# A change to a kernel

A Trainium2 kernel in raw Bass. Each change is traced through the code before it is run; then its result is given, and at the end why.

## The inputs

From the reference program:

~~~python
D_MODEL = 1024
BATCH = 1
SEQ = 256
DEPTH = 1
CHUNK = 64
Q_BLOCK = 128
RMS_EPS = 1e-6
ROPE_THETA = 10000.0
MAX_STREAM_OFFSET_CHUNKS = 512
DA_HEADS = 8
DA_HEAD_DIM = 64
DA_QK_WIDTH = DA_HEADS * 2 * DA_HEAD_DIM
DA_V_DIM = 2 * DA_HEAD_DIM
DA_V_WIDTH = DA_HEADS * DA_V_DIM
MLA_HEADS = 8
MLA_Q_RANK = 384
MLA_KV_RANK = 256
MLA_NOPE_DIM = 128
MLA_ROPE_DIM = 64
MLA_V_DIM = 128
MLA_QK_DIM = MLA_NOPE_DIM + MLA_ROPE_DIM
MLA_V_WIDTH = MLA_HEADS * MLA_V_DIM
IN_SPLITS = (DA_QK_WIDTH, DA_QK_WIDTH, DA_V_WIDTH, MLA_Q_RANK, MLA_KV_RANK, MLA_ROPE_DIM,
             D_MODEL, D_MODEL)
IN_COLS = sum(IN_SPLITS)
D_FF = ((8 * D_MODEL // 3 + 255) // 256) * 256
RET_HEADS = 8
RET_QK_DIM = 64
RET_V_DIM = 128
DSA_HEADS = 8
DSA_HEAD_DIM = 64
DSA_KV_LATENT = 128
IDX_HEADS = 8
IDX_DIM = 64
IDX_TOPK = 256
N_BUCKETS = 32
MAX_DISTANCE = 128
N_GROUPS = 4
EXPERTS_PER_GROUP = 4
N_EXPERTS = N_GROUPS * EXPERTS_PER_GROUP
EXPERT_FF = 256
EXPERT_TOPK = 2
MOE_BLOCK = 4096
def setup_inputs(seed=0):
    out = dict(first_inputs(seed))
    for name, value in second_inputs(seed + 1).items():
        if name != "x":
            out[name + "_2"] = value
    return out
def setup_inputs(seed=0):
    import zlib
    import numpy as np
    out = dict(_drawn_inputs(seed))
    spreads = {}
    factors = {'q_a_norm': 6.802,
     'kv_a_norm': 4.676,
     'b_ada_2': 8.0,
     'norm_mix_g_2': 5.597,
     'ret_gn_g_2': 8.0,
     'dsa_kv_norm_g_2': 8.0,
     'rel_bias_2': 6.849,
     'b_gate_2': 8.0,
     'norm_ffn_g_2': 5.275,
     'b_group_router_2': 8.0,
     'b_expert_router_2': 8.0}
    for name, (base, spread) in spreads.items():
        noise = np.random.default_rng([zlib.crc32(name.encode()), seed]).standard_normal(out[name].shape)
        drawn = base * np.exp(spread * noise) if base else spread * noise
        out[name] = __import__('jax').numpy.asarray(drawn.astype(out[name].dtype))
    for name, factor in factors.items():
        out[name] = (out[name] * factor).astype(out[name].dtype)
    return out
~~~

## The kernel

This version passes the check below. Parts that the changes do not touch are left out, as marked.

~~~python
from contextlib import ExitStack
import numpy as np
import concourse.bass as bass
from concourse import mybir
F32 = mybir.dt.float32
F32R = mybir.dt.float32r
I32 = mybir.dt.int32
ALU = mybir.AluOpType
ACT = mybir.ActivationFunctionType
AX = mybir.AxisListType
P = 128
D = 1024
S = 256
NT = S // P
DK = D // P
CHUNK = 64
HEADS = 8
W = 512
UK = 2
UW = UK * W
NSLOT = 4
LEAD = 3
# ... lines 23 to 28 left out
QR, KVR, ROPE, NOPE = 384, 256, 64, 128
MLA_QK = NOPE + ROPE
C_W = QR + KVR + ROPE
QKV_W = 3 * D
DFF = 2816
EW = 256
N_FFN = DFF // EW
N_EXP = 16
# ... lines 37 to 63 left out
def shape_constants():
# ... lines 65 to 74 left out
    half = np.arange(32, dtype=np.float32)
# ... lines 76 to 91 left out
    one_hot = (bucket[None, :] == np.arange(BUCKETS)[:, None]).astype(np.float32)
    return c, one_hot
# ... lines 94 to 100 stand in the diff
    order += [(f"jn{n}", DK, "act") for n in range(9)]
    order += [(f"gt{n}", DK, "dve") for n in range(4)]
    order += [("ro0", DK, "dve"), ("ro1", DK, "dve"), ("do0", DK // 2, "dve"), ("do1", DK // 2, "dve")]
    order += [("xo0", DK, "dve"), ("xo1", DK, "dve")]
    order += [("MOE", 6 * N_EXP, None)]
    blocks, number, unit, count = {}, 0, 0, {"act": 0, "dve": 0}
    names = []
    for name, nk, engine in order:
# ... lines 109 to 112 left out
        units = -(-nk // UK)
# ... lines 114 to 119 left out
def plan_turns():
    order = [(f"x1.{g}", "dve") for g in range(4)]
# ... lines 122 to 163 left out
    turns, count, names = {}, {"act": 0, "dve": 0}, []
# ... lines 165 to 169 left out
BLOCKS, BLOCK_NAMES, N_UNITS = plan_blocks()
TURNS, TURN_NAMES = plan_turns()
class Counted:
    def __init__(self, engine, done):
        self.engine, self.done, self.n, self.shift = engine, done, 0, 0
# ... lines 175 to 182 left out
def two_blocks(nc, ins, consts, one_hot_d, small_d, lambda_d, router_d, rel_rows, out):
    ctx = ExitStack()
    with ctx:
# ... lines 186 to 195 left out
        a_hi = sb("a_hi", [P, DK, S], F32R)
        a_lo = sb("a_lo", [P, DK, S], F32R)
# ... lines 198 to 221 left out
        lin = psum("lin", [P, 4, W])
# ... lines 223 to 231 left out
        xn, _ = carve(0, NT, D)
# ... lines 233 to 237 left out
        kvb = [qkv[:, t, 0:2 * D] for t in range(NT)]
# ... lines 239 to 241 left out
        gate1 = mod[:, 2 * D:6 * D].rearrange("p (t n) -> p t n", t=NT)
        zz, bt1 = carve(0, NT, IN2_W)
        rt_t, bt2 = carve(bt1, 4, 2 * S)
        gate2, bt3 = carve(bt2, NT, 2 * D)
# ... lines 246 to 284 left out
        used = sem("units_used")
        evac = {"act": sem("blocks_evacuated_by_act"), "dve": sem("blocks_evacuated_by_dve")}
        turned = sem("turn_bank_filled")
        freed = {"act": sem("turn_bank_freed_by_act"), "dve": sem("turn_bank_freed_by_dve")}
# ... lines 289 to 300 left out
        merged = sem("merged_rows_ready")
# ... lines 302 to 314 left out
        xn_ready = sem("normalised_rows_ready")
# ... lines 316 to 340 left out
        first_rows = sem("sums_of_first_token_block")
# ... lines 342 to 373 left out
        def _(sp):
# ... lines 375 to 412 left out
            def load_mlp(name, n, moe):
# ... lines 414 to 416 left out
                pairs = (n - 3) // 2
# ... lines 418 to 476 left out
        def _(pool):
# ... lines 478 to 498 left out
            def norm_job(name):
                number, at, width, eps, n, n_act, n_dve, tokens = jobs[name]
                source = stat[:, at:at + tokens]
                if name.startswith("ret"):
                    pool.wait_ge(var_dve, n_dve)
                    source = stat[:, at + 1:at + 4:2]
                else:
                    pool.wait_ge(sq_act, n_act)
                    if n > tokens:
                        step(pool.tensor_tensor(st("ms", 2, 1), stat[:, at:at + 1], stat[:, at + 1:at + 2], ALU.add))
                        source = st("ms", 2, 1)
# ... lines 510 to 580 left out
        def _(act):
            split_at = [0]
            unit_at = [0]
            sq_at = [0]
            def split(u, shift=0, looped=False):
                s = u % NSLOT
                act.wait_ge(landed[s], 16 * (u // NSLOT + 1) + shift * 4)
                if u >= NSLOT or looped:
                    act.wait_ge(used, u - NSLOT + 1 + shift)
                act.activation(w_hi[:, s, :], raw[:, s, :], ACT.Copy).then_inc(hi_ready, 1)
            def split_to(n):
                while split_at[0] < min(n, N_UNITS):
                    split(split_at[0])
                    split_at[0] += 1
            def fill(n, until=None):
                end = unit_at[0] + n if until is None else BLOCKS[until][1] + BLOCKS[until][2]
                while unit_at[0] < end:
                    split_to(unit_at[0] + LEAD + 1)
                    unit_at[0] += 1
                    for name in BLOCK_NAMES:
                        if BLOCKS[name][1] + BLOCKS[name][2] == unit_at[0]:
                            if BLOCKS[name][3] == "act":
                                evacuate(name)
                            elif name[:2] == "gt":
                                gate_tanh(name)
            def evacuate(name):
# ... lines 607 to 613 stand in the diff
                        i = act.activation(gate1[:, t, c:c + W], lin[:, bank + t, :], ACT.Tanh,
                                           scale=st("half_r", t, 1))
# ... lines 616 to 621 stand in the diff
                        w = LOADS[name][2]
                        i = act.activation(zz[:, t, n * W:n * W + w], lin[:, bank + t, 0:w], ACT.Copy)
                i.then_inc(evac["act"], 1)
            def gate_tanh(name):
                n = int(name[2:])
                act.wait_ge(evac["dve"], BLOCKS[name][4])
                g = gate2[:, :, n * W:(n + 1) * W]
                act.activation(g, g, ACT.Tanh, scale=0.5).then_inc(tanh_ready, 1)
            def block_loop(first, pairs, target, scale=lambda t: 1.0, start=None):
                number, u0, units, _, _ = BLOCKS[first]
                assert u0 + LEAD <= split_at[0] <= u0 + 4 and unit_at[0] == u0
                def pair(i, looped):
                    for j in range(2):
                        for k in range(4):
                            u = u0 + LEAD + 4 * j + k
                            if looped or u >= split_at[0]:
                                split(u, i * 8, looped)
                            if start is not None and not looped:
                                start(4 * j + k)
                        act.wait_ge(used, i * 8 + (u0 + 4 * j + 4))
                        act.nop()
                        bank = 2 * ((number + j) % 2)
                        for t in range(NT):
                            e = act.activation(target[:, t, bass.ds(i * (2 * W) + j * W, W)],
                                               lin[:, bank + t, :], ACT.Copy, scale=scale(t))
                        e.then_inc(evac["act"], 1)
                pair(0, False)
                with act.Fori(1, pairs) as i:
                    pair(i, True)
                split_at[0] = u0 + LEAD + 8 * pairs
                unit_at[0] += 8 * pairs
            def bank_of(name):
                return turn[:, TURNS[name][0] % 2, :]
            def turned_hi(name, hi, k0, nk, scale=1.0):
# ... lines 656 to 666 stand in the diff
                for dst, src, scale in targets:
                    i = act.activation(dst, src, ACT.Copy, scale=scale)
                i.then_inc(freed["act"], 1)
            def squares(name, sources):
                for a, src in enumerate(sources):
# ... lines 672 to 675 left out
                    act.activation(act_junk[:, 0:n], src, ACT.Square, accum_out=ss(name, a)).then_inc(sq_act, 1)
            def exps(n, comps):
# ... lines 678 to 680 left out
                for j in range(comps):
                    for t in range(NT):
# ... lines 683 to 685 left out
                        if comps == 2:
                            src = sco[:, j, c]
                        elif n < 2 * HEADS:
                            src = sco[:, n % 2, c]
                        else:
                            src = dst
# ... lines 692 to 751 left out
            scale = MLA_QK ** -0.5
# ... lines 753 to 758 left out
            for i in range(HEADS + 2):
# ... lines 760 to 763 left out
                fill(MLA_FILL[i])
                if 1 <= i <= HEADS:
# ... lines 766 to 779 stand in the diff
            rows_hi("x2", 0)
            split_to(u_next + 4)
            squares("wo.1", [lin[:, b + 1, :] for b in banks])
            unit_at[0] = u_next
# ... lines 784 to 786 left out
            def silu_step(scale, u_end, shift=0):
                act.wait_ge(used, u_end + shift)
                for t in range(NT):
                    act.activation(act_s[:, t, :], lin[:, t, 0:EW], ACT.Silu, scale=scale(t)).then_inc(silud, 1)
            def mlp(name, label, n, scale=lambda t: 1.0):
                u = BLOCKS[name][1]
                turn0 = TURNS[f"{label}0"][0]
                assert split_at[0] in (u + LEAD, u + 4)
                split_to(u + 6)
                silu_step(scale, u + 4)
                split_to(u + 4 + LEAD)
                u += 4
                def one(e, u, last=False, shift=0, shift_e=0):
                    act.wait_ge(turned, turn0 + e + 1 + shift_e)
                    act.activation(b_hi[:, 0:2, :], turn[:, 0, :].rearrange("p (k n) -> p k n", k=2), ACT.Copy)\
                        .then_inc(turn_hi, 1)
                    for j in range(1 if last else 6):
                        if j == 3:
                            silu_step(scale, u + 4, shift)
                        if u + LEAD + j < N_UNITS:
                            split(u + LEAD + j, shift)
                one(0, u)
                u += 6
                pairs = (n - 3) // 2
                with act.Fori(0, pairs) as i:
                    for j in range(2):
                        one(1 + j, u + 6 * j, False, i * 12, i * 2)
                u += 12 * pairs
                for e in range(1 + 2 * pairs, n):
                    one(e, u, e == n - 1)
                    u += 2 if e == n - 1 else 6
                split_at[0] = min(u + LEAD - 1, N_UNITS)
# ... lines 819 to 825 stand in the diff
            squares("ffn.1", y_bank[1])
            act.wait_ge(x_ready, NT + 1)
            squares("u.0", [x[:, 0, :]])
            split_to(u_next + LEAD)
# ... lines 830 to 836 left out
            act.wait_ge(evac["act"], BLOCKS["jn7"][4])
# ... lines 838 to 841 left out
            for t in range(NT):
                act.activation(gate2[:, t, 0:D], zz[:, t, RG:RG + D], ACT.Tanh, scale=0.5).then_inc(tanh_ready, 1)
# ... lines 844 to 876 left out
            for i in range(HEADS + 2):
# ... lines 878 to 880 left out
                if 1 <= i <= HEADS:
# ... lines 882 to 890 stand in the diff
            act.wait_ge(x_ready, 2 * NT + 1)
            squares("v.0", [x[:, 0, :]])
            split_to(u_next + LEAD)
            rows_hi("v", 0)
# ... lines 895 to 900 left out
            act.activation(mix[0:20, 0:S], sco[0:20, 0, 0:S], ACT.Copy).then_inc(routed_out, 1)
# ... lines 902 to 910 left out
        def _(dve):
            split_at = [0]
            unit_at = [0]
# ... lines 914 to 919 left out
            def split_to(n):
                while split_at[0] < min(n, N_UNITS):
                    split(split_at[0])
                    split_at[0] += 1
            def fill(n, until=None):
                end = unit_at[0] + n if until is None else BLOCKS[until][1] + BLOCKS[until][2]
                while unit_at[0] < end:
                    split_to(unit_at[0] + LEAD + 1)
                    unit_at[0] += 1
                    for name in BLOCK_NAMES:
                        if BLOCKS[name][1] + BLOCKS[name][2] == unit_at[0] and BLOCKS[name][3] == "dve":
                            evacuate(name)
            def evacuate(name):
                number, u0, units, _, _ = BLOCKS[name]
                dve.wait_ge(used, u0 + units)
                bank = 2 * (number % 2)
                kind = name.rstrip("0123456789")
# ... lines 937 to 947 stand in the diff
                        i = dve.tensor_tensor(gate2[:, t, c], lin[:, bank + t, :], bias, ALU.add)
                    i.then_inc(done, 1)
                elif kind in ("pa", "ro"):
                    gate = gate1 if kind == "pa" else gate2
                    if kind == "ro":
                        dve.wait_ge(tanh_ready, NT + 4)
                    for t in range(NT):
                        i = dve.scalar_tensor_tensor(out=gate[:, t, c], in0=gate[:, t, c], scalar=1.0,
                                                     in1=lin[:, bank + t, :], op0=ALU.add, op1=ALU.mult)
# ... lines 957 to 975 stand in the diff
                dve.wait_ge(freed["act"], TURNS["ad5"][2])
                step(dve.tensor_tensor(tmp[:, 0, :], lin[:, bank + t, :], mod[:, 2 * D + n * W:2 * D + (n + 1) * W],
# ... lines 978 to 981 left out
                else:
                    i.then_inc(done, 1)
            def ada_part(g0, i, k):
# ... lines 985 to 987 left out
                dve.wait_ge(ada_in[k % n_s], i * (16 * DK // n_s) + (before + 16 * (k // n_s + 1)))
                if k:
                    dve.wait_ge(ada_done, i * DK + (g0 * DK + k))
                acc = mod[:, bass.ds(i * D + g0 * D, D)]
                dve.scalar_tensor_tensor(out=acc, in0=slots[k % n_s], scalar=c_col[:, k:k + 1], in1=acc,
                                         op0=ALU.mult, op1=ALU.add).then_inc(ada_done, 1)
            def block_loop(first, pairs, beside=None, start=None):
                u0 = BLOCKS[first][1]
                assert u0 + LEAD <= split_at[0] <= u0 + 4 and unit_at[0] == u0
                for k in range(8):
                    if u0 + LEAD + k >= split_at[0]:
                        split(u0 + LEAD + k)
                    if start is not None:
                        start(k)
                with dve.Fori(1, pairs) as i:
                    for k in range(8):
                        split(u0 + LEAD + k, i * 8)
                        if beside is not None:
                            beside(i - 1, k)
                split_at[0] = u0 + LEAD + 8 * pairs
                unit_at[0] += 8 * pairs
            def bank_of(name):
                return turn[:, TURNS[name][0] % 2, :]
            turn_pairs = [0]
            def turned_lo(name, hi, lo, k0, nk, scale=None):
                turn_pairs[0] += 1
                dve.wait_ge(turn_hi, turn_pairs[0])
                src = bank_of(name)[:, 0:nk * S].rearrange("p (k n) -> p k n", k=nk)
                up = hi[:, k0:k0 + nk, :].bitcast(F32)
                if scale is None:
                    i = dve.tensor_tensor(lo[:, k0:k0 + nk, :], src, up, ALU.subtract)
                else:
                    flat = "p k n -> p (k n)"
                    i = dve.scalar_tensor_tensor(out=lo[:, k0:k0 + nk, :].rearrange(flat), in0=src.rearrange(flat),
# ... lines 1022 to 1034 stand in the diff
                rotate(dve, step, tmp, v, trig[:, 0, t, :], trig[:, 1, t, :], trig[:, 2, t, :], groups)
            def row_maxima(n, comps):
# ... lines 1037 to 1047 left out
            def head_scaled(name, n, dst, width):
# ... lines 1049 to 1054 left out
                i.then_inc(freed["dve"], 1)
# ... lines 1056 to 1090 left out
            half, two, whole = mix[:, 0:64], mix[:, 64:128], mix[:, 0:128]
# ... lines 1092 to 1149 left out
            for i in range(HEADS + 2):
# ... lines 1151 to 1172 left out
                if i >= 2:
# ... lines 1174 to 1180 left out
                    j.then_inc(freed["dve"], 1)
                fill(DA_FILL[i][2])
                if i in (6, 7):
                    t = i - 6
                    dve.wait_ge(evac["act"], BLOCKS["uq2"][4])
                    v = qb[:, t, :].rearrange("p (h n) -> p h n", h=HEADS)[:, :, NOPE:MLA_QK]
                    rotate1(v.rearrange("p h (a n) -> p h a n", a=2), t, HEADS)
                    if t == 1:
                        dve.nop().then_inc(roped, 1)
            for g in range(4):
                turned_lo(f"oa.{g}", a_hi, a_lo, 2 * g, 2)
            for i in range(HEADS + 2):
# ... lines 1193 to 1196 left out
                    head_scaled(f"mo{i - 2}", HEADS + i - 2, lambda t: head_out[:, t, i - 2, :], P)
                if i < HEADS:
# ... lines 1199 to 1207 stand in the diff
            dve.wait_ge(rows_in[1], 16)
            dve.wait_ge(rows_in[2], 32)
            banks = [2 * (BLOCKS[f"wo{n}"][0] % 2) for n in range(2)]
            def wo_rows(t):
                weighted(t, [lin[:, b + t, :] for b in banks], rows[:, 1, :], "wo")
# ... lines 1213 to 1219 stand in the diff
            split_to(u_next + 4)
            dve.wait_ge(used, u_next)
            wo_rows(1)
            rows_lo("x2", 1)
            dve.wait_ge(xn_ready, 2 * NT)
            unit_at[0] = u_next
            for counted in (evac["dve"], evac["dve"], rows_used, rows_used):
                dve.nop().then_inc(counted, 1)
            def hidden(e, gate):
                dve.wait_ge(silud, 2 * e)
                for t in range(NT):
                    i = dve.scalar_tensor_tensor(out=hid[:, t, :], in0=act_s[:, t, :], scalar=gate(t),
                                                 in1=lin[:, t, EW:2 * EW], op0=ALU.mult, op1=ALU.mult)
                i.then_inc(hid_ready, 1)
            def mlp(name, n, e0, gated, beside=None, late=None):
                u = BLOCKS[name][1]
                pairs0 = turn_pairs[0]
                def gate_of(e):
                    if not gated:
                        return lambda t: rstd("x2", t)
                    if isinstance(e, int):
# ... lines 1241 to 1248 stand in the diff
                    dve.wait_ge(turn_hi, pairs0 + e + 1 + shift_e)
                    dve.tensor_tensor(b_lo[:, 0:2, :], turn[:, 0, :].rearrange("p (k n) -> p k n", k=2),
                                      b_hi[:, 0:2, :].bitcast(F32), ALU.subtract).then_inc(freed["dve"], 1)
# ... lines 1252 to 1262 left out
                pairs = (n - 3) // 2
# ... lines 1264 to 1276 left out
            wait_norm("x2")
            def gain_u():
                dve.wait_ge(freed["act"], TURNS["ad3"][2])
                dve.wait_ge(pool_rows_in[0], 16)
# ... lines 1281 to 1287 stand in the diff
            dve.wait_ge(x_ready, NT + 1)
            step(gained(0, mod[:, D:2 * D]))
            dve.wait_ge(used, u_next)
# ... lines 1291 to 1299 left out
            for counted in (rows_used, rows_used):
                dve.nop().then_inc(counted, 1)
# ... lines 1302 to 1385 left out
            for i in range(HEADS + 2):
                fill(DSA_FILL[i])
                if i < HEADS:
# ... lines 1389 to 1393 left out
                    dve.scalar_tensor_tensor(out=probs[:, h, 0, :], in0=sco[:, h, 0:SC_W], scalar=64 ** -0.5,
                                             in1=probs[:, h, 1, :], op0=ALU.mult, op1=ALU.add).then_inc(copied, 1)
# ... lines 1396 to 1399 left out
                                lambda t: zz[:, t, DQ + 64 * (i - 2):DQ + 64 * (i - 1)], 64)
                if i < HEADS:
# ... lines 1402 to 1410 stand in the diff
                                          in1=rows[:, 0, :], op0=ALU.add, op1=ALU.mult))
            fill(0, "xo0")
# ... lines 1413 to 1419 stand in the diff
                    rows_lo("v", 0)
                    split_to(u_next + 4)
                    dve.wait_ge(used, u_next)
# ... lines 1423 to 1427 left out
            dve.nop().then_inc(evac["dve"], 1)
# ... lines 1429 to 1466 left out
            dve.tensor_tensor(route_y, v2, v1, ALU.subtract).then_inc(route_in, 1)
# ... lines 1468 to 1477 left out
            step.mark(dve.tensor_tensor(per(r_em, 16), per(r_em, 16), over(route_y, 16), ALU.mult))
            step.wait()
# ... lines 1480 to 1486 stand in the diff
                weighted(t, y_bank[t], mod[:, 5 * D:6 * D])
                step.wait()
                dve.tensor_tensor(x[:, t, :], x[:, t, :], xn[:, t, :], ALU.add).then_inc(x_ready, 1)
            dve.wait_ge(x_ready, 4 * NT)
            dve.wait_ge(rows_in[1], 32)
            for t in range(NT):
                wait_norm(f"fin.{t}")
                dve.scalar_tensor_tensor(out=xn[:, t, :], in0=x[:, t, :], scalar=rstd("fin", t), in1=rows[:, 1, :],
                                         op0=ALU.mult, op1=ALU.mult).then_inc(xn_ready, 1)
        @block.tensor
        def _(pe):
            turn_at = [0]
            unit_at = [0]
# ... lines 1500 to 1503 left out
            def bank_free(name):
                number = BLOCKS[name][0]
                if number >= 2:
                    before = BLOCKS[BLOCK_NAMES[number - 2]]
                    pe.wait_ge(evac[before[3]], before[4])
            def left(name):
                kind = name.rstrip("0123456789")
# ... lines 1511 to 1513 left out
            def product_unit(name, part, shift=0, first=None, tokens=(0, 1)):
                number, u0, units, _, _ = BLOCKS[name]
# ... lines 1516 to 1523 left out
                for k in range(min(UK, nk_all - part * UK)):
                    kt = part * UK + k
                    start, stop = kt == 0, kt == nk_all - 1
                    for t in tokens:
                        c = slice(t * P, (t + 1) * P)
                        i = three(lin[:, 2 * (number % 2) + t, 0:width], hi[:, k0 + kt, c], lo[:, k0 + kt, c],
                                  wh[:, k, 0:width], wl[:, k, 0:width], start, stop)
# ... lines 1531 to 1547 stand in the diff
                    for name in BLOCK_NAMES:
                        _, u0, units, _, _ = BLOCKS[name]
                        if u0 <= unit_at[0] < u0 + units:
                            if unit_at[0] == u0:
# ... lines 1552 to 1562 stand in the diff
                    for j in range(2):
# ... lines 1564 to 1570 stand in the diff
                turn_at[0] += 1
                if number >= 2:
                    _, engine, count = TURNS[TURN_NAMES[number - 2]]
                    pe.wait_ge(freed[engine], count)
                return turn[:, number % 2, :]
            def turn_all(name, sources):
                b = turn_bank(name)
                at = 0
                for src in sources:
                    n, m = src.shape[-1], src.shape[0]
                    i = pe.transpose(b[0:n, at:at + m], src, ident[0:m, 0:m])
                    at += m
                i.then_inc(turned, 1)
            def turn_rows(label, source, n_k=DK):
# ... lines 1585 to 1596 stand in the diff
            def col(v, k, n=P):
                return v[:, k * n:(k + 1) * n]
            def scores(bank, q, k):
# ... lines 1600 to 1608 left out
            def ada_sums(n0, n1):
                pe.wait_ge(ada_done, DK * ((n1 + 1) // 2))
                for n in range(n0, n1):
# ... lines 1612 to 1621 stand in the diff
            def turn_qk(h):
                turn_all(f"qk{h}", [qkv[:, t, c + h * P:c + (h + 1) * P] for c in (0, D) for t in range(NT)])
# ... lines 1624 to 1627 left out
            for i in range(HEADS + 2):
# ... lines 1629 to 1631 left out
                if i < HEADS:
                    pe.wait_ge(freed["act"], TURNS[f"qk{i}"][2])
# ... lines 1634 to 1645 left out
                if i >= 2:
                    h = i - 2
                    pe.wait_ge(freed["act"], TURNS[f"dap{h}"][2])
                    weigh(f"dao{h}", probs_t[:, h % 2, :], [va[t][:, h * P:(h + 1) * P] for t in range(NT)], P)
                fill(DA_FILL[i][2])
            ada_sums(0, 4)
# ... lines 1652 to 1658 stand in the diff
            turn_all("kr", [lat[:, t, QR + KVR:C_W] for t in range(NT)])
            pairs_freed("oa.3")
# ... lines 1661 to 1665 left out
            for i in range(HEADS + 2):
                if i + 2 < HEADS:
                    turn_mq(i + 2)
                if i < HEADS:
                    n = HEADS + i
                    pe.wait_ge(freed["act"], TURNS[f"mq{i}"][2])
# ... lines 1672 to 1683 left out
                if i >= 2:
                    h = i - 2
                    pe.wait_ge(freed["act"], TURNS[f"mp{h}"][2])
                    weigh(f"mo{h}", probs_t[:, h % 2, :], [kvb[t][:, 2 * P * h + P:2 * P * (h + 1)] for t in range(NT)],
                          P)
# ... lines 1689 to 1706 stand in the diff
                    for half in range(2):
                        pe.wait_ge(lo_ready, u + 2 * half + 2 + shift)
                        s = (u + 2 * half) % NSLOT
                        for k in range(4):
                            kt = 4 * half + k
# ... lines 1712 to 1716 left out
                        i.then_inc(used, 2)
                def first_gate_up(u):
                    for t in range(NT):
                        for half in range(2):
                            pe.wait_ge(lo_ready, u + 2 * half + 2)
                            s = (u + 2 * half) % NSLOT
                            for k in range(4):
                                kt = 4 * half + k
                                c = slice(t * P, (t + 1) * P)
                                rh, rl = (v[:, s:s + 2, k * EW:(k + 1) * EW] for v in (w_hi, w_lo))
# ... lines 1727 to 1736 stand in the diff
                    pe.wait_ge(freed["dve"], freed0 + e)
                    pe.wait_ge(lo_ready, u + 2)
                    for t in range(NT):
                        c = slice(t * P, (t + 1) * P)
                        for k in range(2):
# ... lines 1742 to 1746 left out
                            if t == 1:
                                i.then_inc(used, 1)
                        if t == 0:
                            i.then_inc(first_rows, 1)
                def turn_hidden(e, shift_e=0):
                    pe.wait_ge(hid_ready, hid0 + e + 1 + shift_e)
# ... lines 1753 to 1776 left out
                pairs = (n - 3) // 2
# ... lines 1778 to 1794 left out
            def banks_free(last):
                for engine in ("act", "dve"):
                    done = [BLOCKS[n][4] for n in BLOCK_NAMES if BLOCKS[n][3] == engine
                            and BLOCKS[n][1] <= BLOCKS[last][1]]
                    pe.wait_ge(evac[engine], max(done))
# ... lines 1800 to 1813 stand in the diff
            pe.wait_ge(lat_ready, 3 * NT)
            turn_all("lt", [zz[:, t, DKV:DKV + P] for t in range(NT)])
            pe.wait_ge(freed["act"], TURNS["lt"][2])
# ... lines 1817 to 1826 left out
            pe.wait_ge(freed["act"], TURNS["lat"][2])
            turn_all("dt4", [probs_t[:, t, 0:P] for t in range(NT)] + [zz[:, t, DKV:DKV + P] for t in range(NT)])
            for i in range(HEADS + 1):
                if i < HEADS:
                    pe.wait_ge(freed["act"], TURNS[f"rt{i // 2}"][2])
# ... lines 1832 to 1854 left out
            for i in range(HEADS + 2):
# ... lines 1856 to 1867 left out
                if i >= 2:
                    h = i - 2
                    pe.wait_ge(freed["act"], TURNS[f"dsp{h}"][2])
                    weigh(f"dso{h}", probs_t[:, h % 2, :], [dv[:, t, :] for t in range(NT)], 64)
# ... lines 1872 to 1904 stand in the diff
            "w_gate_2", "b_gate_2", "w_o_2", "norm_ffn_g_2", "w_exp_gate_2", "w_exp_up_2", "w_exp_down_2",
            "norm_final_g_2"]
def kernel(**inputs):
# ... lines 1908 to 1922 left out
    for name, value in [(n, a[n]) for n in _WEIGHTS] + list(packed.items()):
        arrays[f"in_{name}_dram"] = value
        aps[name] = nc.dram_tensor(f"in_{name}_dram", value.shape, mybir.dt.from_np(value.dtype),
                                   kind="ExternalInput").ap()
# ... lines 1927 to 1932 left out
~~~

## The check

Each version is built for the chip and then run in the instruction-level simulator with its race detector on. The run must end, and the outputs must be finite and agree with the reference within bounds. A version can fail by a data race, a semaphore race, a deadlock, NaN or inf, wrong values, a read of memory that it has not written, or a refusal by the build. The simulator fills memory that was never written with NaN and refuses most reads of bytes that still belong to an earlier tile.

## Change 1, to the kernel above

~~~diff
--- before.py
+++ after.py
@@ -94,7 +94,7 @@
 def plan_blocks():
     order = [(f"in{n}", DK, "act") for n in range(11)]
     order += [(f"uq{n}", QR // P, "act") for n in range(3)]
-    order += [(f"ukv{n}", KVR // P, "dve") for n in range(4)]
+    order += [(f"ukv{n}", KVR // P, "act") for n in range(4)]
     order += [("in11", DK, "act")]
     order += [(f"{n}", DK, "dve") for n in ("pa0", "pa1", "pb0", "pb1", "wo0", "wo1")]
     order += [("FFN", 6 * N_FFN, None)]
@@ -607,7 +607,8 @@
                 number, u0, units, _, _ = BLOCKS[name]
                 act.wait_ge(used, u0 + units)
                 bank = 2 * (number % 2)
-                kind, n = name[:2], int(name[2:])
+                kind = name.rstrip("0123456789")
+                n = int(name[len(kind):])
                 for t in range(NT):
                     if kind == "in" and n >= 8:
                         c = (n - 8) * W
@@ -616,6 +617,8 @@
                     elif kind == "in":
                         c, w = (n - 6) * W, IN1[n][1]
                         i = act.activation(lat[:, t, c:c + w], lin[:, bank + t, 0:w], ACT.Copy, scale=rstd("x1", t))
+                    elif kind == "ukv":
+                        i = act.activation(kvb[t][:, n * W:(n + 1) * W], lin[:, bank + t, :], ACT.Copy)
                     elif kind == "uq":
                         i = act.activation(qb[:, t, n * W:(n + 1) * W], lin[:, bank + t, :], ACT.Copy)
                     else:
@@ -656,11 +659,11 @@
                 act.wait_ge(turned, TURNS[name][0] + 1)
                 src = bank_of(name)[:, 0:nk * S].rearrange("p (k n) -> p k n", k=nk)
                 act.activation(hi[:, k0:k0 + nk, :], src, ACT.Copy, scale=scale).then_inc(turn_hi, 1)
-            def rows_hi(label, t):
+            def rows_hi(label, t, scale=1.0):
                 for g in (2 * t, 2 * t + 1):
                     act.wait_ge(turned, TURNS[f"{label}.{g}"][0] + 1)
                     act.activation(a_hi[:, 4 * (g % 2):4 * (g % 2) + 4, t * P:(t + 1) * P],
-                                   bank_of(f"{label}.{g}").rearrange("p (k n) -> p k n", k=4), ACT.Copy)\
+                                   bank_of(f"{label}.{g}").rearrange("p (k n) -> p k n", k=4), ACT.Copy, scale=scale)\
                         .then_inc(turn_hi, 1)
             def turned_copy(name, targets):
                 act.wait_ge(turned, TURNS[name][0] + 1)
@@ -766,14 +769,18 @@
                     probs_out(f"mp{i - 1}", i - 1, "mo")
             for g in range(4):
                 turned_hi(f"ob.{g}", a_hi, 2 * g, 2)
-            fill(0, "pb1")
-            for g in range(4):
-                turned_hi(f"mg.{g}", a_hi, 2 * g, 2, 0.5)
+            fill(0, "pb0")
+            u_next = BLOCKS["wo0"][1]
+            split_to(u_next + LEAD)
+            rows_hi("mg", 0, 0.5)
+            split_to(u_next + 4)
+            rows_hi("mg", 1, 0.5)
+            unit_at[0] = u_next
             fill(0, "wo0")
             u_next = BLOCKS["FFN"][1]
             split_to(u_next)
             banks = [2 * (BLOCKS[f"wo{n}"][0] % 2) for n in range(2)]
-            act.wait_ge(first_rows, 1)
+            act.wait_ge(first_rows, 2)
             squares("wo.0", [lin[:, b, :] for b in banks])
             split_to(u_next + LEAD)
             act.wait_ge(used, u_next)
@@ -819,7 +826,7 @@
                 unit_at[0] = u
             act.wait_ge(rstd_ready, jobs["x2"][0] + 1)
             mlp("FFN", "ffn", N_FFN, lambda t: rstd("x2", t))
-            act.wait_ge(first_rows, 2)
+            act.wait_ge(first_rows, 3)
             squares("ffn.0", y_bank[0])
             u_next = BLOCKS["jn0"][1]
             act.wait_ge(used, u_next)
@@ -882,9 +889,13 @@
                     probs_out(f"dsp{i - 1}", i - 1, "dso")
             turned_hi("de.0", b_hi, 0, 2)
             turned_hi("de.1", b_hi, 2, 2)
-            fill(0, "do1")
-            for g in range(4):
-                turned_hi(f"mh.{g}", a_hi, 2 * g, 2, 0.5)
+            fill(0, "do0")
+            u_next = BLOCKS["xo0"][1]
+            split_to(u_next + LEAD - 1)
+            rows_hi("mh", 0, 0.5)
+            split_to(u_next + 4)
+            rows_hi("mh", 1, 0.5)
+            unit_at[0] = u_next
             fill(0, "xo0")
             u_next = BLOCKS["MOE"][1]
             split_to(u_next)
@@ -937,11 +948,7 @@
                 n = int(name[len(kind):])
                 c = slice(n * W, (n + 1) * W)
                 done = evac["dve"]
-                if kind == "ukv":
-                    for t in range(NT):
-                        i = dve.tensor_copy(kvb[t][:, c], lin[:, bank + t, :])
-                    i.then_inc(done, 1)
-                elif kind == "gt":
+                if kind == "gt":
                     dve.wait_ge(rows_in[2], 48)
                     bias = rows[:, 2 + n // 2, (n % 2) * W:(n % 2) * W + W]
                     for t in range(NT):
@@ -957,19 +964,33 @@
                     i.then_inc(done, 1)
                 elif kind in ("pb", "do"):
                     gate = gate1 if kind == "pb" else gate2
-                    cb = slice(D + n * W, D + (n + 1) * W)
                     for t in range(NT):
-                        i = dve.scalar_tensor_tensor(out=gate[:, t, cb], in0=gate[:, t, cb], scalar=1.0,
-                                                     in1=lin[:, bank + t, :], op0=ALU.add, op1=ALU.mult)
-                    i.then_inc(done, 1)
-                    dve.wait_ge(done, BLOCKS[name][4])
-                    for t in range(NT):
-                        dve.tensor_tensor(gate[:, t, c], gate[:, t, c], gate[:, t, cb], ALU.add).then_inc(merged, 1)
+                        merge_rows(name, gate, t)
+                    dve.nop().then_inc(done, 1)
                 elif kind == "wo":
                     pass
                 else:
                     for t in range(NT):
                         gated_rows(n, t, done if t == NT - 1 else None)
+            def merge_rows(name, gate, t):
+                n = int(name[2:])
+                c, cb = slice(n * W, (n + 1) * W), slice(D + n * W, D + (n + 1) * W)
+                step(dve.scalar_tensor_tensor(out=gate[:, t, cb], in0=gate[:, t, cb], scalar=1.0,
+                                              in1=lin[:, 2 * (BLOCKS[name][0] % 2) + t, :], op0=ALU.add, op1=ALU.mult))
+                dve.tensor_tensor(gate[:, t, c], gate[:, t, c], gate[:, t, cb], ALU.add).then_inc(merged, 1)
+            def merge_last(name, gate, label, next_block, count):
+                u_next = BLOCKS[next_block][1]
+                split_to(u_next)
+                dve.wait_ge(first_rows, count)
+                merge_rows(name, gate, 0)
+                split_to(u_next + 1)
+                dve.wait_ge(used, u_next)
+                merge_rows(name, gate, 1)
+                rows_lo(label, 0, 0.5)
+                split_to(u_next + 4)
+                rows_lo(label, 1, 0.5)
+                dve.nop().then_inc(evac["dve"], 1)
+                unit_at[0] = u_next
             def gated_rows(n, t, done):
                 c = slice(n * W, (n + 1) * W)
                 bank = 2 * (BLOCKS[f"xo{n}"][0] % 2)
@@ -1022,13 +1043,18 @@
                                                  scalar=scale, in1=up.rearrange(flat), op0=ALU.mult,
                                                  op1=ALU.subtract)
                 i.then_inc(freed["dve"], 1)
-            def rows_lo(label, t):
+            def rows_lo(label, t, scale=None):
                 for g in (2 * t, 2 * t + 1):
                     turn_pairs[0] += 1
                     dve.wait_ge(turn_hi, turn_pairs[0])
                     part = (slice(None), slice(4 * (g % 2), 4 * (g % 2) + 4), slice(t * P, (t + 1) * P))
-                    dve.tensor_tensor(a_lo[part], bank_of(f"{label}.{g}").rearrange("p (k n) -> p k n", k=4),
-                                      a_hi[part].bitcast(F32), ALU.subtract).then_inc(freed["dve"], 1)
+                    src = bank_of(f"{label}.{g}").rearrange("p (k n) -> p k n", k=4)
+                    if scale is None:
+                        i = dve.tensor_tensor(a_lo[part], src, a_hi[part].bitcast(F32), ALU.subtract)
+                    else:
+                        i = dve.scalar_tensor_tensor(out=a_lo[part], in0=src, scalar=scale, in1=a_hi[part].bitcast(F32),
+                                                     op0=ALU.mult, op1=ALU.subtract)
+                    i.then_inc(freed["dve"], 1)
             def wait_norm(name):
                 dve.wait_ge(rstd_ready, jobs[name][0] + 1)
             def rotate1(v, t, groups):
@@ -1199,9 +1225,8 @@
                     row_sums(HEADS + i)
             for g in range(4):
                 turned_lo(f"ob.{g}", a_hi, a_lo, 2 * g, 2)
-            fill(0, "pb1")
-            for g in range(4):
-                turned_lo(f"mg.{g}", a_hi, a_lo, 2 * g, 2, 0.5)
+            fill(0, "pb0")
+            merge_last("pb1", gate1, "mg", "wo0", 1)
             fill(0, "wo0")
             u_next = BLOCKS["FFN"][1]
             split_to(u_next)
@@ -1213,7 +1238,7 @@
                 add_normed("wo", t)
                 dve.wait_ge(x_ready, t + 1)
                 gained(t, rows[:, 2, :]).then_inc(xn_ready, 1)
-            dve.wait_ge(first_rows, 1)
+            dve.wait_ge(first_rows, 2)
             wo_rows(0)
             split_to(u_next + LEAD - 1)
             rows_lo("x2", 0)
@@ -1241,8 +1266,10 @@
                         return lambda t: st("gates", N_EXP * t + e, 1)
                     return lambda t: stat[:, bass.ds(e + (cols["gates"][0] + N_EXP * t), 1)]
                 assert split_at[0] in (u + LEAD, u + 4)
+                if not gated:
+                    split_to(u + 6)
+                hidden(e0 + 1, gate_of(0))
                 split_to(u + 6)
-                hidden(e0 + 1, gate_of(0))
                 split_to(u + 4 + LEAD)
                 u += 4
                 def one(e, u, last=False, shift=0, shift_e=0, beside=None):
@@ -1281,7 +1308,7 @@
                 step(dve.scalar_tensor_tensor(out=mod[:, D:2 * D], in0=mod[:, D:2 * D], scalar=1.0, in1=rows[:, 0, :],
                                               op0=ALU.add, op1=ALU.mult))
             mlp("FFN", N_FFN, 0, False, lambda i, k: ada_part(2, i, k), gain_u)
-            dve.wait_ge(first_rows, 2)
+            dve.wait_ge(first_rows, 3)
             u_next = BLOCKS["jn0"][1]
             weighted(0, y_bank[0], rows[:, 3, :], "ffn")
             add_normed("ffn", 0)
@@ -1402,9 +1429,8 @@
                     row_sums(2 * HEADS + i)
             turned_lo("de.0", b_hi, b_lo, 0, 2)
             turned_lo("de.1", b_hi, b_lo, 2, 2)
-            fill(0, "do1")
-            for g in range(4):
-                turned_lo(f"mh.{g}", a_hi, a_lo, 2 * g, 2, 0.5)
+            fill(0, "do0")
+            merge_last("do1", gate2, "mh", "xo0", 4)
             dve.wait_ge(rows_in[0], 32)
             dve.wait_ge(freed["act"], TURNS["ad9"][2])
             step(dve.scalar_tensor_tensor(out=mod[:, 4 * D:5 * D], in0=mod[:, 4 * D:5 * D], scalar=1.0,
@@ -1413,7 +1439,7 @@
             u_next = BLOCKS["MOE"][1]
             split_to(u_next)
             dve.wait_ge(evac["dve"], BLOCKS["xo0"][4])
-            dve.wait_ge(first_rows, 3)
+            dve.wait_ge(first_rows, 5)
             for t in range(NT):
                 if t == 1:
                     split_to(u_next + LEAD - 1)
@@ -1480,7 +1506,7 @@
             step(dve.tensor_tensor(st("gates"), r_oh, r_em, ALU.add))
             mlp("MOE", N_EXP, N_FFN, True)
             dve.wait_ge(freed["act"], TURNS["ad11"][2])
-            dve.wait_ge(first_rows, 4)
+            dve.wait_ge(first_rows, 6)
             for t in range(NT):
                 if t == 1:
                     dve.wait_ge(used, N_UNITS)
@@ -1531,17 +1557,20 @@
                 if 1 in tokens:
                     i.then_inc(used, 1)
                 return i
-            def block_by_rows(name, label=None, ready=None):
-                for part in range(4):
+            def block_by_rows(name, label=None, *rows_from):
+                bank_free(name)
+                units = BLOCKS[name][2]
+                for part in range(units):
                     i = product_unit(name, part, tokens=(0,))
                     if label is not None and part == 2:
-                        turn_second(label, ready)
+                        turn_second(label, *rows_from)
                 if label is None:
                     i.then_inc(first_rows, 1)
                 else:
                     pairs_freed(f"{label}.3")
-                for part in range(4):
+                for part in range(units):
                     product_unit(name, part, tokens=(1,))
+                unit_at[0] += units
             def fill(n, until=None):
                 end = unit_at[0] + n if until is None else BLOCKS[until][1] + BLOCKS[until][2]
                 while unit_at[0] < end:
@@ -1552,11 +1581,11 @@
                                 bank_free(name)
                             product_unit(name, unit_at[0] - u0)
                     unit_at[0] += 1
-            def block_loop(first, pairs, label, ready):
+            def block_loop(first, pairs, label, count):
                 number, u0, units, engine, count = BLOCKS[first]
                 for before in BLOCK_NAMES[max(0, number - 2):number]:
                     pe.wait_ge(evac[BLOCKS[before][3]], BLOCKS[before][4])
-                block_by_rows(first, label, ready)
+                block_by_rows(first, label, count)
                 for part in range(4):
                     product_unit(first, part, 0, (number + 1, u0 + 4))
                 with pe.Fori(1, pairs) as i:
@@ -1564,7 +1593,7 @@
                         pe.wait_ge(evac[engine], i * 2 + (count - 2 + j))
                         for part in range(4):
                             product_unit(first, part, i * 8, (number + j, u0 + 4 * j))
-                unit_at[0] += 8 * pairs
+                unit_at[0] += 8 * pairs - 4
             def turn_bank(name):
                 number = TURNS[name][0]
                 assert number == turn_at[0], (name, number, turn_at[0])
@@ -1585,12 +1614,15 @@
                 for g in range(-(-n_k // 2)):
                     turn_all(f"{label}.{g}", [source(t, k) for k in range(2 * g, min(n_k, 2 * g + 2))
                                               for t in range(NT)])
-            def turn_first(label, t):
+            def turn_block(label, t, source, ready, count):
+                pe.wait_ge(ready, count + t)
                 for g in (2 * t, 2 * t + 1):
-                    turn_all(f"{label}.{g}", [col(xn[:, t, :], k) for k in range(4 * (g % 2), 4 * (g % 2) + 4)])
-            def turn_second(label, ready):
-                pe.wait_ge(xn_ready, ready)
-                turn_first(label, 1)
+                    turn_all(f"{label}.{g}", [col(source[:, t, :], k) for k in range(4 * (g % 2), 4 * (g % 2) + 4)])
+            def turn_first(label, count, source=xn, ready=xn_ready):
+                turn_block(label, 0, source, ready, count)
+                pairs_freed(f"{label}.1")
+            def turn_second(label, count, source=xn, ready=xn_ready):
+                turn_block(label, 1, source, ready, count)
             def pairs_freed(name):
                 _, engine, count = TURNS[name]
                 pe.wait_ge(freed[engine], count)
@@ -1612,10 +1644,8 @@
                     pe.matmul(turn_bank(f"ad{n}"), ones[:, :].broadcast_to([P, P]), mod[:, n * W:(n + 1) * W],
                               start=True, stop=True).then_inc(turned, 1)
             pe.wait_ge(tables_in, 16)
-            pe.wait_ge(xn_ready, 1)
-            turn_first("x1", 0)
-            pairs_freed("x1.1")
-            block_loop("in0", 3, "x1", NT)
+            turn_first("x1", 1)
+            block_loop("in0", 3, "x1", 1)
             fill(0, "in7")
             pe.wait_ge(roped_qk, 1)
             pe.wait_ge(evac["act"], BLOCKS["in7"][4])
@@ -1652,7 +1682,7 @@
             pe.wait_ge(freed["dve"], TURNS["dao7"][2])
             turn_rows("oa", lambda t, k: head_out[:, t, k, :])
             pe.wait_ge(roped, 1)
-            pe.wait_ge(evac["dve"], BLOCKS["ukv3"][4])
+            pe.wait_ge(evac["act"], BLOCKS["ukv3"][4])
             qh = [qb[:, t, :].rearrange("p (h n) -> p h n", h=HEADS) for t in range(NT)]
             for g in range(4):
                 turn_all(f"mr{g}", [qh[t][:, 2 * g + a, NOPE:MLA_QK] for a in range(2) for t in range(NT)])
@@ -1689,18 +1719,13 @@
             pe.wait_ge(freed["dve"], TURNS["mo7"][2])
             turn_rows("ob", lambda t, k: head_out[:, t, k, :])
             pairs_freed("ob.3")
-            fill(0, "pb1")
-            pe.wait_ge(merged, 2 * NT)
-            turn_rows("mg", lambda t, k: col(gate1[:, t, :], k))
-            pairs_freed("mg.3")
-            fill(0, "wo0")
-            bank_free("wo1")
+            fill(0, "pb0")
+            block_by_rows("pb1")
+            turn_first("mg", NT + 1, gate1, merged)
+            block_by_rows("wo0", "mg", NT + 1, gate1, merged)
             block_by_rows("wo1")
-            unit_at[0] += 4
-            pe.wait_ge(xn_ready, NT + 1)
-            turn_first("x2", 0)
-            pairs_freed("x2.1")
-            def mlp(name, label, n, hid0, rows_label, ready, beside=lambda t, half: None):
+            turn_first("x2", NT + 1)
+            def mlp(name, label, n, hid0, rows_label, count, beside=lambda t, kt: None):
                 u = BLOCKS[name][1]
                 turn0, _, freed0 = TURNS[f"{label}0"]
                 def gate_up(u, shift=0):
@@ -1727,10 +1752,10 @@
                                 i = three(lin[:, t, :].rearrange("p (a n) -> p a n", a=2), a_hi[:, kt, c],
                                           a_lo[:, kt, c], rh, rl, kt == 0, kt == DK - 1)
                                 if (t, kt) == (0, 5):
-                                    turn_second(rows_label, ready)
+                                    turn_second(rows_label, count)
+                                beside(t, kt)
                             if t == 1:
                                 i.then_inc(used, 2)
-                            beside(t, half)
                         if t == 0:
                             pairs_freed(f"{rows_label}.3")
                 def last_down(e, u):
@@ -1800,14 +1825,12 @@
                     pe.wait_ge(freed[engine], max(TURNS[n][2] for n in TURN_NAMES[:turn_at[0]]
                                                   if TURNS[n][1] == engine))
             banks_free("pb1")
-            mlp("FFN", "ffn", N_FFN, 0, "x2", 2 * NT)
+            mlp("FFN", "ffn", N_FFN, 0, "x2", NT + 1)
             pe.wait_ge(one_hot_in, 16)
             b = turn_bank("bv")
             pe.matmul(b[0:HEADS, 0:SC_W], rel_bias[:, :], mix[0:BUCKETS, :], start=True, stop=True).then_inc(turned, 1)
-            pe.wait_ge(xn_ready, 2 * NT + 1)
-            turn_first("u", 0)
-            pairs_freed("u.1")
-            block_loop("jn0", 4, "u", 3 * NT)
+            turn_first("u", 2 * NT + 1)
+            block_loop("jn0", 4, "u", 2 * NT + 1)
             ada_sums(4, 8)
             fill(0, "jn8")
             ada_sums(8, 12)
@@ -1872,33 +1895,28 @@
             pe.wait_ge(freed["dve"], TURNS["dso7"][2])
             turn_rows("de", lambda t, k: col(zz[:, t, DQ:DQ + W], k), 4)
             pairs_freed("de.1")
-            fill(0, "do1")
-            pe.wait_ge(merged, 4 * NT)
-            turn_rows("mh", lambda t, k: col(gate2[:, t, :], k))
-            pairs_freed("mh.3")
-            fill(0, "xo0")
-            bank_free("xo1")
+            fill(0, "do0")
+            block_by_rows("do1")
+            turn_first("mh", 3 * NT + 1, gate2, merged)
+            block_by_rows("xo0", "mh", 3 * NT + 1, gate2, merged)
             block_by_rows("xo1")
-            unit_at[0] += 4
-            pe.wait_ge(xn_ready, 3 * NT + 1)
-            turn_first("v", 0)
-            pairs_freed("v.1")
+            turn_first("v", 3 * NT + 1)
             pe.wait_ge(route_lo, 1)
             pe.wait_ge(copied, HEADS)
-            def route(t, half):
-                if (t, half) == (0, 1):
+            def route(t, kt):
+                if (t, kt) == (0, DK - 1):
                     pairs_freed("v.3")
                     for k in range(DK):
                         m = three(sco[0:20, 0, 0:S], router_hi[:, k, :], router_lo[:, k, :], a_hi[:, k, :],
                                   a_lo[:, k, :], k == 0, k == DK - 1)
                     m.then_inc(routed, 1)
-                if (t, half) == (1, 0):
+                if (t, kt) == (1, 1):
                     pe.wait_ge(routed_out, 1)
                     for b in range(NT):
                         m = pe.transpose(sco[:, 1, b * 20:b * 20 + 20], mix[0:20, b * P:(b + 1) * P], ident[0:20, 0:20])
                     m.then_inc(routed, 1)
             banks_free("xo0")
-            mlp("MOE", "moe", N_EXP, N_FFN, "v", 4 * NT, route)
+            mlp("MOE", "moe", N_EXP, N_FFN, "v", 3 * NT + 1, route)
 _WEIGHTS = ["x", "positions", "w_in", "w_uq", "w_ukv", "w_proj_a", "w_proj_b", "w_o", "w_ffn_gate", "w_ffn_up",
             "w_ffn_down", "ln_mix_pre", "ln_mix_post", "ln_ffn_pre", "ln_ffn_post", "c_2", "w_ada_2", "b_ada_2",
             "norm_mix_g_2", "w_in_2", "ret_gn_g_2", "w_dsa_kv_up_2", "rel_bias_2", "w_ret_out_2", "w_dsa_out_2",
~~~

### Trace

1. The diff, in its order.
- `plan_blocks`: `ukv0..3` move from "dve" to "act", which shifts `BLOCKS[..][4]` for both engines.
- ACT `evacuate`: kind parsed by `rstrip`; a `ukv` branch writes `kvb` from `lin`.
- ACT `rows_hi`: gains `scale`.
- ACT after `ob`: `mg` in row halves, `a_hi`; `first_rows` goes 1 to 2, and 2 to 3 after FFN.
- ACT after `de`: `mh` in row halves.
- DVE `evacuate`: `ukv` removed; `pb`/`do` use `merge_rows`; new `merge_last`.
- DVE `rows_lo`: `scale`; `merge_last` calls for `pb1` and `do1`; `first_rows` waits become 2, 3, 5, 6; split order in `mlp`.
- PE `block_by_rows`: own `bank_free`, own `unit_at`, `*rows_from`.
- PE `block_loop`: parameter `ready` becomes `count`; `unit_at` adds `8 * pairs - 4`.
- PE `turn_block`, `turn_first`, `turn_second`: waits on `ready` at `count + t`.
- PE callers: x1, `ukv3` wait, `mg`, `wo0`, `wo1`, x2, `beside(t, kt)`, u, `mh`, `xo0`, `xo1`, v, `route`.

2. `ukv` on ACT. Is `kvb` written before the PE reads it, and are the old bytes free? ACT waits `used >= u0 + units`, then writes `kvb[t][:, n*W:(n+1)*W]`, 2D columns over n = 0..3. The PE waits `evac["act"]` at `BLOCKS["ukv3"][4]` before the `mr` turns. ScalarE may read PSUM and write SBUF. `name.rstrip("0123456789")` gives "ukv" and n = 0..3. For "in10" it gives "in", 10, as before. The old bytes are q and k, read by PE transposes; `used` is raised by later PE matmuls, which complete in program order as the Trainium skill's TensorE page states. The counts follow the plan, since the engine name in the order list is what changed. Closed.

3. `pb1` by rows. Could the four slots stall? Token 0 walks all four units before any `used` increment. Splitting unit u0+3 needs `used >= u0 + 3 - 4 + 1 = u0`, satisfied by `pb0`. DVE reaches it in `merge_last` through `split_to(u_next)`; ACT through `split_to(u_next + LEAD)`, whose unit u_next+2 needs `used >= u_next - 1`. The PE gives `used` for `pb1` without waiting on the splits of `wo0`. No stall.

4. Merged counts. `pb0` gives merged 1, 2. The PE raises `first_rows` to 1; DVE runs `merge_rows("pb1", gate1, 0)`, merged 3. `turn_first("mg", NT + 1, gate1, merged)` waits 3 + 0 = 3. DVE waits `used >= u_next`, merges token 1, merged 4; `turn_second` waits 3 + 1 = 4. DVE reads `lin` bank+0 while the PE writes bank+1: separate PSUM banks. Between them, product units 0..2 of `wo0` need `lo_ready` up to u_next+3; DVE gives unit u_next before the merge, then `rows_lo("mg", 0)`, then `split_to(u_next + 4)`, which needs only `used >= u_next`. The second `rows_lo` waits for the turn after part 2. The cycle does not form.

5. Is `a_hi` overwritten while `pb1` reads it? `rows_hi("mg", 0)` waits on `turned` of mg.0, raised by a PE transpose issued after all of `pb1`. For token 1, `mg.2` comes after token-0 units of `wo0`, which read the other token half. Closed by PE order.

6. The `dve.nop().then_inc(evac["dve"], 1)` after the merges: a nop increment is no completion signal by the Trainium skill's PSUM page. The readers of `lin` are each wrapped in `step(...)`, and the following add carries `merged`; the body of `step` is left out. For `pb1`, the nop comes after `rows_lo(label, 1)`, whose `turn_hi` wait depends on merged 4, after the `lin` reads in the same queue. For `pb0` it rests on `step`; the dependent add right after it uses the same `step` for its read-after-write. No fault is shown.

7. `first_rows` totals: `pb1` 1, `wo1` 2, FFN 3, `do1` 4, `xo1` 5, MOE 6. `wo0` and `xo0` have a label and add none. The consumers wait 1, 2, 3, 4, 5, 6. These agree.

8. PE `block_loop`. The new header is `def block_loop(first, pairs, label, count):` and its first line is `number, u0, units, engine, count = BLOCKS[first]`. Does the parameter survive? It does not: the unpacking rebinds `count` to the cumulative evacuation number. The later `block_by_rows(first, label, count)` therefore passes `BLOCKS[first][4]`.

9. First call: `block_loop("in0", 3, "x1", 1)`. `in0` is the first "act" block. The loop wait `i * 2 + (count - 2 + j)` at i = 1, j = 0 equals `count`, which must be the evacuation of `in0`, so count = 1. `turn_second("x1", 1)` waits `xn_ready >= 1 + 1 = 2 = NT`. By coincidence the first call is right.

10. Second call: `block_loop("jn0", 4, "u", 2 * NT + 1)`. The "act" blocks up to `jn0`: `in0..in10` are 11, `uq0..2` make 14, `ukv0..3` make 18, `in11` makes 19, `jn0` is 20. The body of the count assignment is left out, but `evac` is never shown reset and the loop wait uses the value as an absolute count, so it is cumulative. Then `turn_second("u", 20)` runs `pe.wait_ge(xn_ready, 20 + 1)`. The intended number is 5 + 1 = 6.

11. Can `xn_ready` reach 21? The passing code waited for NT at x1, 2 * NT at x2, 3 * NT at u and 4 * NT at v, one increment per token block, and the final norm adds 2 more: 10 in all for the kernel. At this point it can reach 6. The v and final increments also need the PE to move on, since `v` rows come from `xo1` products. So the PE queue stops at the wait after part 2 of `jn0` token 0. ACT in `rows_hi` for u.2 waits on `turned`, DVE waits on `turn_hi`, and none raises `xn_ready` further.

12. Remaining places. The second half: `do1` has 4 k-tiles, 2 units, so `block_by_rows` with `range(units)` is right; `xo0` waits merged 7 and 8, matching 4 + 2 from `do0` + 2. `unit_at` in `block_loop`: 4 + 8 * pairs - 4 = 8 * pairs, right. `route(t, kt)` at (0, 7) waits v.3 freed, which the turn at (0, 5) precedes. FFN passes `NT + 1`, so x2's second turn waits 4, right.

13. Weighing. Everything printed before `jn0` closes, and the shadowed `count` bites there on every schedule: a wait for 21 on a semaphore that can stand at 6. No tensor written earlier is shown to be wrong. The forecast is a hang of the PE in the second block's first projection, with ACT and DVE waiting behind it.

Verdict before the run: it deadlocks (chance of passing: 3 in 100).

### Result

The version deadlocked.

~~~text
DeadlockException: Deadlock detected!
simulate(): machine quiescent with 24 timeline(s) still parked — deadlock:
  core 0 I-1964: parked on SemWait { wait: SyncWait { sync_type: semaphore, id: 109, ant_name: Some("turn_bank_filled"), wait_mode: sem_ge_imm, wait_value: Some(95), wait_reg: None }, receive_overhead_ns: 8 }
  core 0 I-3474: parked on SemWait { wait: SyncWait { sync_type: semaphore, id: 112, ant_name: Some("turned_hi_ready"), wait_mode: sem_ge_imm, wait_value: Some(37), wait_reg: None }, receive_overhead_ns: 7 }
[cut]
~~~

## Trying a fix

Steps 8 to 11 found this fault. The two printed waits, `turn_bank_filled` for 95 and `turned_hi_ready` for 37, fit ACT and DVE waiting behind the PE at u.2. The message is cut before any `xn_ready` wait. The repair must keep the caller's row count apart from the evacuation count.

~~~diff
--- before.py
+++ after.py
@@ -1582,9 +1582,9 @@
                             product_unit(name, unit_at[0] - u0)
                     unit_at[0] += 1
-            def block_loop(first, pairs, label, count):
+            def block_loop(first, pairs, label, rows_count):
                 number, u0, units, engine, count = BLOCKS[first]
                 for before in BLOCK_NAMES[max(0, number - 2):number]:
                     pe.wait_ge(evac[BLOCKS[before][3]], BLOCKS[before][4])
-                block_by_rows(first, label, count)
+                block_by_rows(first, label, rows_count)
                 for part in range(4):
                     product_unit(first, part, 0, (number + 1, u0 + 4))
~~~

`turn_second` now waits for `xn_ready` 2 at x1 and 6 at u, and the loop still uses the evacuation count. No counter or space changes. The risk is a second fault in parts the hang may have hidden: `do1` by rows, the `mh` turns at `merged` 7 and 8, and the moved `route` and gated split. Their printed counts agree, and `split_to(u_next + 4)` precedes the gated `hidden`, so a pass is likely. Chance of passing: 88 in 100.

The patched version passed the check.

The run confirms that with `rows_count` kept apart the whole kernel ends with right values, the second block's `mh`, `xo0` and `route` included; the patched version was not run on a chip. The patch cures the fault, adds no order and gives up nothing of the change. No other place to mend shows in the printed code. Tying 95 and 37 to u.2 leaned on left-out code.

## Why change 1 failed

A Python unpacking that assigns a parameter's name replaces the caller's value for the rest of the body. Here `number, u0, units, engine, count = BLOCKS[first]` does that before `count` is passed on. Before the change the parameter was called `ready`, which the unpacking left alone. By the code, a chip would hang too, since no increment can bring the semaphore to 21; it was not run there.

The trace in hindsight. The forecast was right. Steps 8 to 11 decided it and hold: harmless at `in0` (2 = 2), fatal at `jn0` (21 against 6). Step 10 rests on the left-out body of `plan_blocks` for the 20, and step 11 on partly left-out code for the increments of `xn_ready`; the result fits both but prints neither number. Step 6 rests on the unseen body of `step`; the patched version keeps the same nops and merges and passes, so under the simulator that doubt is settled, for a chip not.

To carry over. When a change renames a parameter of a helper, check that no unpacking or assignment in its body binds the new name before its use, and compute the resulting wait for every caller, since the first call can agree by coincidence.
